# A change to a kernel

A Trainium2 kernel in raw Bass. Each change is traced through the code before it is run; then its result is given, and at the end why.

## The inputs

From the reference program:

~~~python
D_MODEL = 2048
BATCH = 1
SEQ = 512
DEPTH = 2
N_EVEN = (DEPTH + 1) // 2
N_ODD = DEPTH // 2
RMS_EPS = 1e-6
DA_HEADS = 8
DA_QK_DIM = 64
DA_V_DIM = 2 * DA_QK_DIM
DA_WIDTH = DA_HEADS * DA_V_DIM
DA_QK_WIDTH = DA_HEADS * 2 * DA_QK_DIM
DA_QBLOCK = 128
GD_HEADS = 8
GD_DK = 128
GD_DV = 128
GD_WIDTH = GD_HEADS * GD_DV
GD_QKV = 2 * GD_HEADS * GD_DK + GD_WIDTH
GD_CONV = 4
GD_CHUNK = 64
EVEN_MIX = DA_WIDTH + GD_WIDTH
EV_A_END = 2 * DA_QK_WIDTH + 2 * DA_WIDTH
EV_SPLITS = (DA_QK_WIDTH, 2 * DA_QK_WIDTH, 2 * DA_QK_WIDTH + DA_WIDTH, EV_A_END, EV_A_END + GD_QKV, EV_A_END + GD_QKV + GD_WIDTH, EV_A_END + GD_QKV + GD_WIDTH + GD_HEADS)
EVEN_IN = EV_A_END + GD_QKV + GD_WIDTH + 2 * GD_HEADS
SW_HEADS = 32
SW_KV_HEADS = 4
SW_GROUP = SW_HEADS // SW_KV_HEADS
SW_HEAD_DIM = 64
SW_WIDTH = SW_HEADS * SW_HEAD_DIM
SW_KV_WIDTH = SW_KV_HEADS * SW_HEAD_DIM
SW_WINDOW = 128
ODD_SPLITS = (SW_WIDTH, SW_WIDTH + SW_KV_WIDTH, SW_WIDTH + 2 * SW_KV_WIDTH)
def setup_inputs(seed: int = 0) -> dict:
    key = jax.random.key(seed)
    ks = jax.random.split(key, 21)
    f32 = jnp.float32
    d = D_MODEL
    def nrm(k, shape, s):
        return jax.random.normal(k, shape, f32) * s
    dt = jnp.exp(jax.random.uniform(ks[14], (N_EVEN, GD_HEADS), f32, math.log(1e-3), math.log(1e-1)))
    return {
        'x': nrm(ks[0], (BATCH, SEQ, d), 1.0),
        'c': nrm(ks[1], (BATCH, d), 1.0),
        'norm_w': 1.0 + nrm(ks[2], (DEPTH, d), 0.02),
        'ada_w': nrm(ks[3], (DEPTH, d, 3 * d), 0.5 * d ** -0.5),
        'ada_b': nrm(ks[4], (DEPTH, 3 * d), 0.02),
        'ev_w_in': nrm(ks[5], (N_EVEN, d, EVEN_IN), d ** -0.5),
        'ev_w_out': nrm(ks[6], (N_EVEN, EVEN_MIX, d), EVEN_MIX ** -0.5),
        'ev_lam_q1': nrm(ks[7], (N_EVEN, DA_QK_DIM), 0.1),
        'ev_lam_k1': nrm(ks[8], (N_EVEN, DA_QK_DIM), 0.1),
        'ev_lam_q2': nrm(ks[9], (N_EVEN, DA_QK_DIM), 0.1),
        'ev_lam_k2': nrm(ks[10], (N_EVEN, DA_QK_DIM), 0.1),
        'ev_diff_norm': 1.0 + nrm(ks[11], (N_EVEN, DA_V_DIM), 0.02),
        'ev_conv_w': nrm(ks[12], (N_EVEN, GD_CONV, GD_QKV), GD_CONV ** -0.5),
        'ev_A_log': jnp.log(jax.random.uniform(ks[13], (N_EVEN, GD_HEADS), f32, 1.0, 16.0)),
        'ev_dt_bias': dt + jnp.log(-jnp.expm1(-dt)),
        'ev_delta_norm': 1.0 + nrm(ks[15], (N_EVEN, GD_DV), 0.02),
        'od_w_in': nrm(ks[16], (N_ODD, d, ODD_IN), d ** -0.5),
        'od_w_out': nrm(ks[17], (N_ODD, SW_WIDTH, d), SW_WIDTH ** -0.5),
        'od_sinks': nrm(ks[18], (N_ODD, SW_HEADS), 0.5),
        'final_norm_w': 1.0 + nrm(ks[19], (d,), 0.02),
    }
def setup_inputs(seed=0):
    import zlib
    import numpy as np
    out = dict(_drawn_inputs(seed))
    spreads = {}
    factors = {'norm_w': 8.0,
     'ada_b': 3.316,
     'ev_lam_q1': 64.0,
     'ev_lam_k1': 64.0,
     'ev_lam_q2': 8.0,
     'ev_lam_k2': 8.0,
     'ev_diff_norm': 8.0,
     'ev_A_log': 3.03,
     'ev_delta_norm': 8.0,
     'od_sinks': 64.0,
     'final_norm_w': 8.382}
    for name, (base, spread) in spreads.items():
        noise = np.random.default_rng([zlib.crc32(name.encode()), seed]).standard_normal(out[name].shape)
        drawn = base * np.exp(spread * noise) if base else spread * noise
        out[name] = jnp.asarray(drawn.astype(out[name].dtype))
    for name, factor in factors.items():
        out[name] = (out[name] * factor).astype(out[name].dtype)
    return out
~~~

## The kernel

This version passes the check below. Parts that the changes do not touch are left out, as marked.

~~~python
from contextlib import ExitStack
import numpy as np
import concourse.bass as bass
from concourse import mybir
F32 = mybir.dt.float32
F32R = mybir.dt.float32r
ALU = mybir.AluOpType
ACT = mybir.ActivationFunctionType
AX = mybir.AxisListType.X
P = 128
D = 2048
T = 512
KC = D // P
# ... lines 14 to 18 left out
NH0 = 8
# ... lines 20 to 33 left out
NG1 = 4
GH = 8
SLOTS = 8
# ... lines 37 to 77 left out
def build(nc, t, debug=None):
    ctx = ExitStack()
    with ctx:
# ... lines 81 to 145 left out
        S = sb("S", [P, P], where=l0)
# ... lines 147 to 194 left out
        both = [sb(f"both{i}", [P, T], where=l1) for i in range(2)]
# ... lines 196 to 205 left out
        psum = ctx.enter_context(nc.psum_tensor("psum", [P, 8, 512], F32))
        bank = [psum[:, i, :] for i in range(8)]
        PJ = bank[0:2]
        SA0, SA1, TR, OA, GO, GW = bank[2:8]
# ... lines 210 to 240 left out
        ada_sum = sem("ada_sum")
        ada_out = sem("ada_out")
# ... lines 243 to 334 left out
        t1_ok = sem("t1_ok")
# ... lines 336 to 339 left out
        tr1_ok = sem("tr1_ok")
        ev1_ok = sem("ev1_ok")
        pv1_ok = sem("pv1_ok")
        y1_ok = sem("y1_ok")
# ... lines 344 to 364 left out
        B_OUT0, B_L1 = NH0, NH0 + 4
# ... lines 366 to 393 left out
            if n < 2:
                return ((ba_sb, 1), (silu_ok, 1))[n]
            h, c = STREAM0[n - 2]
            return ((raw_in, 4 * h + 1), (raw_in, 4 * h + 2), (raw_in, 4 * h + 3), (silu_ok, silu_n(h, "z3")),
                    (aqk_ok, 2 * h + 1), (aqk_ok, 2 * h + 2), (raw_in, 4 * h + 4), (silu_ok, silu_n(h, "z7")))[c]
        WSUB, WDN, LAMA, LAMB, LEPS, LAM, OEPS = 0, 1, 2, 3, 4, 5, 24
        C_NORM, C_FIN, C_DIFF, C_DELTA = 16, 48, 64, 65
        LATE = [k for k in range(KC) if k % NH0 < NH0 - 1] + [KC - 1, NH0 - 1]
        DA_S, DA_B, DA_C, DA_T = (0, 0, 0, 13), (0, 5, 8, 13), (4, 7, 12, 15), (8, 8, 13, 18)
        LAST_S, LAST_C, LAST_T = (-2, 0, 3, 4), (0, 2, 4, 6), (2, 4, 7, 8)
        LAST_HI, LAST_LO = {1: 3, 4: 4, 6: 5, 8: 6}, {1: 3, 4: 4, 7: 5, 9: 6}
        LAST_W = (0, 3, 5, 7)
        LAST_ADA = 10
        DA_S_AT = (0, P, 0, 0)
        DA_BANKS = ((SA0, SA1), (SA0, SA1), (OA[:, P:4 * P], TR), (SA0, SA1))
        SLOT_VALUES, LAST_VALUES, LAST_SUMS = 19, 9, 11
        SCAN = ((None, 59, 61), (63, 65, 67), (68, 70, 72), (73, 75, 77))
        LAST_SCAN = ((None, 58, 60), (61, 63, 64), (65, 67, 68), (69, 71, 73))
        I0 = 32
        INV = {1: (34, 36, 39), 2: (42, 44, 47), 3: (50, 52)}
        both_parts = lambda t: t[:, 0:2 * P].rearrange("p (a c) -> p a c", a=2)
        L1_T = [[(16 * w + 19, 16 * w + 19) for w in range(3)] + [(65, 68)] for g in range(NG1)]
        L1_V = [[16 * w + 25 for w in range(3)] + [73] for g in range(NG1)]
        L1_T[-1][3], L1_V[-1][3] = (66, 67), 69
        KV_SPLIT = {4: 3}
        SC1 = ((SA0, SA1), (GW, OA))
# ... lines 420 to 425 stand in the diff
            return {s: left.get(s, []) + own.get(s, []) for s in {*left, *own}}
        def head_col(ap, h):
            return ap[:, :, bass.ds(h, 1)]
        def in_piece(n, q):
            if PIECES[n] in SPARE:
                return (*in_ada, *in_xr)[q], 16 * SPARE[PIECES[n]]
            return in_ada_p[q], 16 * sum(p not in SPARE for p in PIECES[:n + 1])
        IN_BASE = 16 * len(SPARE)
        def piece_cols(n):
            h = PIECES[n][1]
            return slice(0, ADA_W) if h is None else slice(256 * h, 256 * h + 256)
        def piece_w(n, q, j):
            e, h = PIECES[n]
            return ada_q[q][:, j * ADA_W:(j + 1) * ADA_W] if h is None else ada_q[q][:, h * 1024 + j * 256:h * 1024 + j * 256 + 256]
        block = ctx.enter_context(nc.Block())
        @block.sync
        def _(sp):
            sp.dma_start(params[:], t["params"]).then_inc(in_par, 16)
            for q in range(4):
                sp.dma_start(res[:, q * 4 * T:(q + 1) * 4 * T], t["x_t"][q]).then_inc(in_x[q], 16)
            def load_w(it, m, n0):
                if it * m + n0 < 2:
                    sp.wait_ge(wle_ok, 7 + n0)
                wait(sp, w_lo_ok, it * (4 * m) + 4 * (n0 - 1))
                sp.dma_start(w_raw[w_ring(n0)][:], w_pack[bass.ds(it * m + n0, 1), :, :].rearrange("a p c -> (a p) c"))\
                    .then_inc(in_w[w_ring(n0)], 16)
            def first_ada(n, q):
                (e, h), before = PIECES[n], LAST_PIECE.get(PIECES[n][0] - 1, -1)
# ... lines 454 to 462 left out
            for q in range(4):
                first_ada(0, q)
            early_w(0)
            for q in range(4):
                first_ada(1, q)
            first_ada(2, 0)
            for n in range(2, len(PIECES)):
                e, h = PIECES[n]
                first_ada(n, 1)
                if h != 1:
                    early_w(e)
                first_ada(n, 2)
                first_ada(n, 3)
                if n + 1 < len(PIECES):
                    first_ada(n + 1, 0)
            sp.dma_start(lamv[:], t["lam"]).then_inc(in_const, 16)
            sp.dma_start(sums[:], t["consts2"]).then_inc(in_const, 16)
            sp.dma_start(const[:], t["consts0"]).then_inc(in_const, 16)
            load_w(0, 0, 0)
            load_w(0, 0, 1)
            sp.wait_ge(ada_p_used, P_USED[-1])
            sp.wait_ge(ade_used, D_USED[-1])
            def ada_pair(n):
                wait(sp, ada_used, 2 * n - 2)
                sp.dma_start(ada_t[:, n % 2 * 2 * ADA_W:(n % 2 + 1) * 2 * ADA_W], ada_late[n]).then_inc(in_ada[n % 2], 16)
            def head_loads(h):
# ... lines 489 to 495 stand in the diff
                        sp.wait_ge(g_spilled, 16)
                    if c == 5 and h < NH0 - 1:
                        sp.wait_ge(qg_ok, h + 1)
                        sp.dma_start(gB[:], g_spill[h + 1:h + 2, :].to_broadcast([P, T])).then_inc(in_g, 16)
            for h in range(NH0):
                head_loads(h)
            def out_loads(i, n0, nxt, xr_, base):
                for c in range(2):
                    wait(sp, res_ok, i * 2 + (base + c - 1))
                    n = 2 * i + c
                    sp.dma_start(xr_[c][:, 0:T], x_spill[n] if base else t["x_t"][n // 4, :, n % 4 * T:n % 4 * T + T])\
                        .then_inc(in_xr[c], 16)
                    if n > 0 and (nxt or n < KC - 2):
                        load_w(i, 2, n0 + c + 2)
                    if not base and n > 0:
                        ada_pair(8 * B_OUT0 + 2 * n)
                        ada_pair(8 * B_OUT0 + 2 * n + 1)
            def out_stores(i):
                for c in range(2):
                    sp.wait_ge(res_ok, i * 2 + (c + 1))
                    sp.dma_start(x_spill[bass.ds(i * 2 + c, 1), :, :].rearrange("a p t -> (a p) t"),
                                 res[:, bass.ds(i * (2 * T) + c * T, T)]).then_inc(spilled, 16)
            load_w(0, 2, N_OUT0 + 1)
            for n in range(2):
                ada_pair(8 * B_OUT0 + n)
            load_w(0, 2, N_OUT0 + 2)
# ... lines 522 to 538 left out
            def group_loads(g):
                for c in range(1, 9):
# ... lines 541 to 546 left out
                    ada_pair(8 * (B_L1 + g) + c - 1)
            group_loads(0)
            for g in range(1, NG1):
# ... lines 550 to 553 left out
            sp.wait_ge(y1_ok, 4 * NG1)
# ... lines 555 to 569 left out
        def _(pe):
# ... lines 571 to 593 left out
            EARLY = [PJ[0], PJ[1], SA0, SA1, TR, GO, OA]
# ... lines 595 to 625 left out
            for i, k in enumerate(DIRECT):
                pe.wait_ge(sq_ok, k + 1)
                mm(OA, ones, hh[i % 2][:], start=(i == 0), stop=False).then_inc(ss_d, 1)
# ... lines 629 to 632 left out
            mm(OA, ones, sqx[:], start=False, stop=True).then_inc(ss_k, 1)
# ... lines 634 to 670 left out
            def gates_sums():
                pe.wait_ge(gates_ok, 1)
                g_all = gate_g[:].rearrange("p t h -> p (t h)")
                for j, m in enumerate((con("tri"), sums[:, 0:P], sums[:, P:2 * P], ones, sums[:, 2 * P:3 * P])):
                    mm(OA[:, 32 * j:32 * j + 32], m, g_all, start=True, stop=True)
# ... lines 676 to 789 left out
            def scan_b(h, c):
                cc = slice(c * P, c * P + P)
                pe.wait_ge(vn_ok, h * 4 + c + 1)
                if c > 0:
                    mm(GO[:, cc], S[:], qg[:, cc], start=True, stop=False)
                ins = mm(GO[:, cc], vnew[:], qkd[:, c, :], start=(c == 0), stop=True)
# ... lines 796 to 804 left out
            def scores(h, b):
                if b == 0:
                    pe.wait_ge(aqk_ok, h * 2 + 2)
                    pe.wait_ge(off_ok[3], h + 1)
                elif b == 2 and h < NH0 - 1:
                    pe.wait_ge(vtok_ok, h + 1)
                    if h == 0:
                        pe.wait_ge(gates_ok, 2)
                    wait(pe, dy_ok, h)
                elif b > 1 or h == NH0 - 1:
                    pe.wait_ge(da_t, h * 8 + 2 * b)
                    if h < NH0 - 1:
                        pe.wait_ge(ATev_ok, h * 4 + 2)
                E, a = P * (b + 1), DA_S_AT[b] if h < NH0 - 1 else 0
                for m, dst in enumerate(DA_BANKS[b] if h < NH0 - 1 else (SA0, SA1)):
                    mm(dst[:, a:a + E], aq[R[m], b * P:b * P + P], ak[R[m], 0:E], start=True, stop=True).then_inc(sc_ok, 1)
# ... lines 821 to 830 left out
            def values(h):
                pe.wait_ge(ATev_ok, h * 4 + 4)
                pe.wait_ge(ada_out, h + 1)
                for b in range(TT):
                    for j in range(b + 1):
                        a = (b * (b + 1) // 2 + j) * P
                        ins = mm(OA[:, b * P:b * P + P], vtok[:, j, :], AT[:, a:a + P], start=(j == 0), stop=(j == b))
                ins.then_inc(pv_ok, 1)
            def ada_stage(b, out):
                pe.wait_ge(ada_used, 16 * (b + 1))
                wait(pe, ada_out, b)
                for j in range(4):
                    for q in range(4):
                        ins = mm(out[Q[q], j:j + 1], ada_acc[:, j * P + 32 * q:j * P + 32 * q + 32], ones[:, 0:1], start=True, stop=True,
                                 tile_position=(0, 32 * q))
                ins.then_inc(ada_sum, 1)
            def head_ada(h):
                if h == 0:
                    pe.wait_ge(gates_ok, 2)
                else:
                    pe.wait_ge(dy_ok, h)
                ada_stage(h, OA)
            def scan_stages(h, st, first):
                for c, slots in enumerate(LAST_SCAN if h == NH0 - 1 else SCAN):
                    for slot, product in zip(slots, (scan_a, solve, scan_b)):
                        if slot is not None and slot // (8 * SLOTS) == first // (8 * SLOTS):
                            st.setdefault(slot - first, []).append(lambda c=c, product=product: product(h, c))
            def tail_stages(h):
                st = {}
                scan_stages(h, st, 8 * SLOTS)
                for b in range(TT):
                    last = h == NH0 - 1
# ... lines 863 to 870 stand in the diff
                st = {24: [g_rows] if h == 0 else [],
# ... lines 872 to 879 stand in the diff
                        st.setdefault(slot, []).append(lambda l=l, product=product: product(h, l))
                st[INV[2][2]].append(lambda: v_tokens(h))
                if h < NH0 - 1:
# ... lines 883 to 888 stand in the diff
                if before is not None:
                    for s, fs in tail_stages(before).items():
                        st[s] = fs + st.get(s, [])
                else:
                    st.update({8: [gates_turn], 18: [gates_sums]})
# ... lines 894 to 900 stand in the diff
                    p = proj_part(h, s)
                    if p is not None:
                        n = AT0[h, 0] + p // SLOTS
                        proj_slot(n, 0, 0, p % SLOTS, bank_out(n) if p % SLOTS == 0 else None,
                                  done=half0_ok if h == NH0 - 1 and s == 8 * SLOTS - 5 else None)
            head(0)
            for h in range(1, NH0):
                head(h, h - 1)
            tail = tail_stages(NH0 - 1)
            tail[LAST_SUMS] = [lambda: norm_sums(NH0 - 1)]
            for s in range(2 * SLOTS - 1):
                for f in tail.get(s, []):
                    f()
                if s >= 1:
                    c = (s - 1) % 2
                    proj_slot(N_OUT0 + c, 0, 0, (s - 1) // 2, bank_out(N_OUT0 + c),
                              first=KC, order=LATE)
            def row_sums(stage, osq_):
                pe.wait_ge(acc_ok, (KC - 2) * (stage + 1))
                mm(TR, ones, (sqa0, sqa1)[stage][:], start=True, stop=False)
                if stage == 0:
                    ada_stage(B_OUT0 + 3, OA)
                pe.wait_ge(osq_ok, KC * (stage + 1))
                mm(TR, ones, osq_[1][:], start=False, stop=True).then_inc(oss_ok, 1)
            def out_chunks(i, n0, base, first, last, osq_):
                for c in range(2):
                    if first:
                        proj_slot(n0 + c, 2, i, SLOTS - 1, first=KC, order=LATE)
                    else:
                        for s in range(SLOTS):
                            proj_slot(n0 + c, 2, i, s, (res_ok, i * 2 + (base + c - 1)))
                            if s == 1 and c == 0 and i % 2 == 0:
                                ada_stage(B_OUT0 + i // 2 - 1, OA)
                if last:
# ... lines 935 to 961 left out
                    proj_slot(N_KV + c, 0, 0, s, (kvf_ok, c - 1))
            pe.wait_ge(kvf_ok, 3)
            for i in range(TT):
                ins = nc.tensor.transpose(GO[:, i * P:i * P + P], kv_f[:, i * P:i * P + P], ident)
            ins.then_inc(vup_ok, 1)
            def v_second():
                pe.wait_ge(kvf_ok, 4)
                pe.wait_ge(vall_ok, 1)
                for i in range(TT):
                    ins = nc.tensor.transpose(GO[:, i * P:i * P + P], kv_f[:, i * P:i * P + P], ident)
                ins.then_inc(vup_ok, 1)
            def scores1(g, w):
                if w == 0:
                    pe.wait_ge(in_kv, g * 32 + 48)
                    pe.wait_ge(sc_zero, 4)
                pe.wait_ge(q1_ok, g * 4 + w + 1)
                wait(pe, t1_ok, 16 * g + 4 * w)
                wait(pe, ev1_ok, g * GH + 2 * w)
                for n in range(4):
                    for half_ in range(2):
                        q0, k0 = n * P + 64 * half_, n % 2 * 256 + 64 * half_
                        for r in range(2):
                            ins = mm(SC1[n // 2][r][R[half_], k0:k0 + 192], q1[R[r], w * T + q0:w * T + q0 + 64],
                                     kcur[R[r], q0:q0 + 192], start=True, stop=True, tile_position=(64 * r, 64 * half_))
                    if n % 2 == 1:
                        ins.then_inc(s1_ok, 1)
# ... lines 988 to 995 stand in the diff
                    ins = nc.tensor.transpose((TR, OA)[u % 2][:, n * P:n * P + P], pr[u % 2][:, n * P:n * P + P], ident)
                ins.then_inc(tr1_ok, 1)
            def values1(g, w):
                if w == 0:
                    pe.wait_ge(vcur_ok, g + 1)
# ... lines 1001 to 1006 stand in the diff
                        for r in range(2):
                            mm(out[R[r], n * 64:n * 64 + 64], vcur[:, n, :] if half_ or n == 0 else vmix[:, n - 1, :],
                               prT[r][:, q0:q0 + 64], start=(n == 0), stop=False)
                for n in range(1, 4):
                    for half_, out in enumerate((GO, TR)):
                        q0 = n * P + 64 * half_
                        for r in range(2):
                            ins = mm(out[R[r], n * 64:n * 64 + 64], vcur[R[half_], n - 1, :], prT[r][R[half_], T + q0:T + q0 + 64],
# ... lines 1015 to 1022 stand in the diff
                    st.setdefault(L1_T[g][w][0], []).append(lambda w=w: turn1(g, 2 * w))
# ... lines 1024 to 1030 stand in the diff
                for s in range(8 * SLOTS):
                    for f in st.get(s, []):
                        f()
                    c, free = s // SLOTS, None
                    if s % SLOTS == 0:
                        free = ((q1_ok, z1_ok)[c % 2], g * 4 + c // 2)
                        if g == 0 and c < 2:
                            free = (kvf_ok, 3 + c)
                    proj_slot(N_L1 + c, 8, g, s % SLOTS, free, done=half_ok if g == NG1 - 1 and s == 8 * SLOTS - 5 else None)
            group(0)
            for g in range(1, NG1):
                group(g, g - 1)
            tail = merged({}, group_stages(NG1 - 1))
            for s in range(SLOTS - 1):
                for f in tail.get(s, []):
                    f()
                for c, part in TAIL1[s]:
                    proj_slot(N_OUT1 + c, 0, 0, part, ((q1_ok, z1_ok)[c], 4 * NG1), first=3 * KC)
            def last_chunks(i, first):
                for c in range(2):
                    if first:
                        for s in range(SLOTS - 1 - c, SLOTS):
                            proj_slot(N_OUT1 + c, 2, i, s, first=3 * KC)
                    else:
                        for s in range(SLOTS):
                            proj_slot(N_OUT1 + c, 2, i, s, (res_ok, i * 2 + (KC + c - 1)))
# ... lines 1057 to 1073 left out
            def part_sum(p, c):
                t0, t1 = PARTS[p]
                if c == 0:
                    pe.wait_ge(acc_ok, 2 * KC - 5)
                    mm((TR, OA)[p][:, t0:t1], ones, sqa1[:, t0:t1], start=True, stop=False)
                pe.wait_ge(sq_part, 2 * p + c + 1)
                ins = mm((TR, OA)[p][:, t0:t1], ones, osq2[c][:, t0:t1], start=False, stop=(c == 1))
# ... lines 1081 to 1097 left out
        def _(act):
# ... lines 1099 to 1130 left out
            rstd(rstd0[:], OA, 1.0 / D).then_inc(rstd_ok, 1)
# ... lines 1132 to 1149 left out
            for h, (buf, bank_) in enumerate(zip(hh + sq + [sqx, rstd0], (PJ[1], SA0, SA1, TR, GO, OA))):
# ... lines 1151 to 1157 left out
            def gates_b():
                act.wait_ge(gsteps, 3)
                for j, dst in ((1, c_kg), (2, c_kd)):
                    f(dst[:].rearrange("p t h -> p (t h)"), OA[:, 32 * j:32 * j + 32], ACT.Exp)
                f(egl[:].rearrange("p t h -> p (t h)"), OA[:, 96:128], ACT.Exp).then_inc(gsteps_a, 1)
# ... lines 1163 to 1220 left out
            def scan_stages(h, st, first):
                for c, slots in enumerate(LAST_SCAN if h == NH0 - 1 else SCAN):
                    if slots[1] // (8 * SLOTS) == first // (8 * SLOTS):
                        st.setdefault(slots[1] - first, []).append(lambda c=c: new_values(h, c))
# ... lines 1225 to 1241 left out
            def rule_square(h):
                act.wait_ge(so_ok, h * 4 + 4)
                f(tA[:], GO, ACT.Square).then_inc(gsq_ok, 1)
            def att_square(h):
                act.wait_ge(pv_ok, h + 1)
                f(pa[1][:], OA, ACT.Square).then_inc(dsq_ok, 1)
# ... lines 1248 to 1258 left out
            def tail_stages(h):
                st = {}
                for b in range(TT):
                    last = h == NH0 - 1
                    if not last or b > 0:
                        st.setdefault((LAST_S if last else DA_B)[b] + 1, []).append(lambda b=b: exps(h, b))
                    if last or b > 1:
                        st.setdefault((LAST_T if last else DA_T)[b], []).append(lambda b=b: turn_copy(h, b))
                    elif b == 1:
                        st.setdefault(DA_T[1], []).append(lambda: turn_copy_two(h))
                scan_stages(h, st, 8 * SLOTS)
                st.setdefault(9 if last else 18, []).append(lambda: rule_square(h))
                st.setdefault(LAST_VALUES if last else SLOT_VALUES, []).append(lambda: att_square(h))
                st.setdefault(LAST_VALUES + 1 if last else 20, []).append(lambda: sums_hi(h))
                return st
            def head_stages(h):
# ... lines 1275 to 1283 left out
                for l in (1, 2):
                    st.setdefault(INV[l][0], []).append(lambda l=l: y_whole(h, l))
                st.setdefault(INV[3][0], []).append(lambda: y_copy(h))
# ... lines 1287 to 1291 left out
            def head(h, before=None):
                st = head_stages(h)
                st[23] = [lambda: nc.scalar.preload_act_table_set("natural_log_exp_and_others"), lambda: k_root(h)]
                if before is not None:
                    st[24] = [lambda: norm_rstd(before)] + st[24]
                    for s, fs in tail_stages(before).items():
                        st[s] = fs + st.get(s, [])
# ... lines 1299 to 1301 left out
                for s in range(NC0 * SLOTS):
                    for g in st.get(s, []):
# ... lines 1304 to 1325 left out
            for s in range(max(tail) + 1):
                for g in tail.get(s, []):
# ... lines 1328 to 1390 left out
            def group_stages(g):
                st = {}
                for w in range(4):
                    st.setdefault(16 * w + 12, []).append(lambda w=w: exps1(g, 2 * w))
                    st.setdefault(16 * w + 13, []).append(lambda w=w: exps1(g, 2 * w + 1))
                return st
            def group(g, before=None):
                st = merged(group_stages(g), group_stages(before) if before is not None else {})
                for s in range(8 * SLOTS):
                    if s % SLOTS == 0 and s > 0:
                        (z1_tanh if s // SLOTS % 2 == 0 else q1_copy)(g, (s // SLOTS - 1) // 2)
                    if g == NG1 - 1 and s == 8 * SLOTS - 3:
                        act.wait_ge(half_ok, 1)
                        split_y1(range(0, 2))
                    for h in st.get(s, []):
                        h()
                    if g == NG1 - 1 and s >= 7 * SLOTS:
# ... lines 1408 to 1411 left out
                if g == NG1 - 1:
                    split_y1(range(2, 4))
                z1_tanh(g, 3)
            def split_y1(ks):
                for k in ks:
                    act.wait_ge(y1_ok, k + 1)
                    f(mov_hi[:, k * T:k * T + T], res[:, k * T:k * T + T], ACT.Copy).then_inc(hi_ok, 1)
            group(0)
            for g in range(1, NG1):
# ... lines 1421 to 1437 left out
            for p, (t0, t1) in enumerate(PARTS):
# ... lines 1439 to 1445 left out
                step(f(rs2[0][:, t0:t1], (TR, OA)[p][:, t0:t1], ACT.Ln, scale=1.0 / D, bias=EPS))
                f(GO[:, t0:t1], rs2[0][:, t0:t1], ACT.Exp, scale=-0.5).then_inc(frs_ok[0], 1)
                f(rs2[1][:, t0:t1], rs2[0][:, t0:t1], ACT.Exp, scale=-0.5).then_inc(frs_ok[1], 1)
        @block.vector
        def _(dve):
# ... lines 1451 to 1472 left out
            def ada_next(b, kk):
                dve.wait_ge(in_ada[kk // 2 % 2], IN_BASE + 64 * b + 16 * (kk // 4 + 1))
                if kk > 0:
                    dve.wait_ge(ada_used, 16 * b + kk)
                else:
                    wait(dve, ada_sum, b)
                ada_tile(kk)
            def ada_finish(b, out):
                dve.wait_ge(ada_sum, b + 1)
                c = slice(ADA_AT[b], ADA_AT[b] + 4)
                V.tensor_tensor(mod[:, c], out[:, 0:4], ada_b[:, c], ALU.add).then_inc(ada_out, 1)
# ... lines 1484 to 1501 left out
            def early_ada(n, q):
                e, acc = PIECES[n][0], ada_acc_of(PIECES[n][0])[:, piece_cols(n)]
                if q == 0:
                    dve.wait_ge(silu_c_ok, 1)
                    wait(dve, ada_col, LAST_PIECE.get(e - 2, -1) + 1)
# ... lines 1507 to 1551 left out
            for n, (e, h) in enumerate(PIECES):
# ... lines 1553 to 1559 left out
                if UNITS[n][0] == 0:
                    wait(dve, ada_col, LAST_PIECE.get(e - 2, -1) + 1)
# ... lines 1562 to 1585 left out
            for h, (buf, bank_) in enumerate(zip(hh + sq + [sqx, rstd0], (PJ[1], SA0, SA1, TR, GO, OA))):
# ... lines 1587 to 1607 left out
            def gates_c():
                dve.wait_ge(gsum, 1)
                flat = lambda ap: ap[:].rearrange("p t h -> p (t h)")
                V.tensor_copy(flat(gc), OA[:, 0:32])
                V.tensor_copy(kd[0:NH0, :], TR[0:NH0, :]).then_inc(grow_ok, 1)
                V.tensor_copy(flat(first_sum), OA[:, 128:160]).then_inc(gsteps, 1)
# ... lines 1614 to 1776 left out
                    if m == 0 and (b > 1 or h == NH0 - 1 and b > 0):
                        dve.wait_ge(at_ok, h * 4 + (b if pb is pa and h < NH0 - 1 else b - 1))
                    V.scalar_tensor_tensor(out=pb[m][:, plane_cols(h, b)], in0=con("dist0")[:, T - E:T],
                                           scalar=con("slope0")[:, bass.ds(h, 1)], in1=src[:, a:a + E],
                                           op0=ALU.mult, op1=ALU.subtract).then_inc(da_t, 1)
                for m in range(2):
                    dve.wait_ge(da_t, h * 8 + (2 * b + m + 1))
                    V.tensor_reduce(s_[:, m:m + 1], pb[m][:, plane_cols(h, b)], AX, ALU.min).then_inc(da_m, 1)
            def combine(h, b):
                E = plane_cols(h, b)
                dve.wait_ge(da_p, h * 8 + (2 * b + 2))
                pb, s_ = plane(h, b)
                step(V.reciprocal(s_[:, 4:6], s_[:, 2:4]))
                step(V.tensor_tensor(s_[:, 6:8], s_[:, 4:6], small[:, LAMA:LAMB + 1], ALU.mult))
                step(V.tensor_scalar(pb[0][:, E], pb[0][:, E], s_[:, 6:7], None, ALU.mult))
                V.scalar_tensor_tensor(out=pb[0][:, E], in0=pb[1][:, E], scalar=s_[:, 7:8], in1=pb[0][:, E],
                                       op0=ALU.mult, op1=ALU.add).then_inc(da_a, 1)
            def scan_stages(h, st, first):
                for c, (a, _, b) in enumerate(LAST_SCAN if h == NH0 - 1 else SCAN):
                    if c > 0 and a // (8 * SLOTS) == first // (8 * SLOTS):
                        st.setdefault(a - first, []).append(lambda c=c: right_side(h, c))
                    if c < TT - 1 and b // (8 * SLOTS) == first // (8 * SLOTS):
                        st.setdefault(b - first, []).append(lambda c=c: new_state(h, c))
            def tail_stages(h):
                st = {}
                scan_stages(h, st, 8 * SLOTS)
# ... lines 1803 to 1810 stand in the diff
                st.setdefault(LAST_VALUES if last else 19, []).insert(0, lambda: sums_in(h))
                st.setdefault(LAST_VALUES + 1 if last else 21, []).append(lambda: sums_lo(h))
                st.setdefault(29, []).append(lambda: gated(h, OA, pa[1], WSUB, 0, drn_ok, dy_ok))
                return st
            def head_stages(h):
                st = {10: [lambda: conv(h, 0, (0, 1))], 12: [lambda: conv(h, 0, (2, 3))], 14: [lambda: conv_silu(h, 0)],
                      16: [lambda: conv(h, 1, (0, 1))], 17: [lambda: conv(h, 1, (2, 3))], 19: [lambda: conv_silu(h, 1)],
                      23: [lambda: k_sums(h)],
                      27: [lambda: kk_decay(h)], 34: [lambda: qk_decay(h)], 35: [lambda: q_decay(h)],
                      39: [lambda: k_scaled(h)], 43: [lambda: corner_beta(h)], 33: [lambda: z_silu(h, 3)] if h >= N_EARLY else [],
                      37: [lambda: conv(h, 2, (0, 1))], 41: [lambda: conv(h, 2, (2, 3))], 45: [lambda: conv_silu(h, 2)],
                      I0: [lambda: inverse_start(h)],
                      I0 + 24: [lambda: across(h)],}
                scan_stages(h, st, 0)
                if h == 0:
                    st.update({20: [lambda: spread_g(h)], 25: [lambda: decay_exponents(h)]})
                else:
                    st[20] = [lambda: decay_exponents(h)]
                for l in (1, 2):
# ... lines 1830 to 1835 stand in the diff
                if before is not None:
                    for s, fs in tail_stages(before).items():
                        st[s] = fs + st.get(s, [])
                else:
                    for slot, stage in ((9, gates_a), (12, gates_b), (19, gates_c), (21, gates_d)):
                        st[slot] = [stage] + st.get(slot, [])
# ... lines 1842 to 1849 stand in the diff
                        split_y(1)
                    p = proj_part(h, s)
                    if p is not None and p % 2 == 1:
                        split_lo(AT0[h, 0] + p // SLOTS + 1, 0, 0, p % SLOTS // 2)
# ... lines 1854 to 1860 stand in the diff
                    split_y(5)
            head(0)
            for h in range(1, NH0):
                head(h, h - 1)
            tail = tail_stages(NH0 - 1)
            def ada_four(n):
                for kk in range(n % 4 * 4, n % 4 * 4 + 4):
                    ada_next(B_OUT0 + n // 4, kk)
            for s in range(max(tail) + 1):
                for g in tail.get(s, []):
                    g()
                if s == LAST_ADA:
                    ada_four(0)
                if s in LAST_LO:
                    split_y(2 * LAST_LO[s])
                    split_y(2 * LAST_LO[s] + 1)
                if s in LAST_W:
                    split_lo(N_OUT0 + 1, 0, 0, LAST_W.index(s))
            split_y(KC - 2)
            split_y(KC - 1)
            def add_square(n, base, osq_):
                seen = (KC - 2) * (base // KC)
                dve.wait_ge(osq_ok, base + n + 1)
                if n >= 2:
                    dve.wait_ge(acc_ok, seen + n - 1)
                acc = (sqa0, sqa1)[base // KC]
                V.tensor_tensor(acc[:], acc[:], osq_[n % 2][:], ALU.add).then_inc(acc_ok, 1)
            def out_chunks(i, n0, base, xr_, xbase, gate, osq_, last_n=False, after=None, split=False):
                for c in range(2):
# ... lines 1890 to 1895 left out
                    if base == 0:
                        if n % 4 == 0 and n > 0:
                            ada_finish(B_OUT0 + n // 4 - 1, OA)
# ... lines 1899 to 1916 left out
            ada_finish(B_OUT0 + 3, OA)
# ... lines 1918 to 1921 left out
            dve.wait_ge(ada_out, B_OUT0 + 4)
# ... lines 1923 to 1933 left out
            V.tensor_copy(vall[:, :, 0:P], tile4(GO)).then_inc(vall_ok, 1)
            for out in (SA0, SA1, GW, OA):
                V.memset(out, 0.0).then_inc(sc_zero, 1)
            dve.wait_ge(spilled, 16 * 16)
            def v_second():
                dve.wait_ge(vup_ok, 2)
                step(V.tensor_copy(vall[:, :, P:2 * P], tile4(GO)))
# ... lines 1941 to 1945 left out
            def biased1(g, w, hf):
                dve.wait_ge(s1_ok, 8 * g + 2 * w + hf + 1)
                for r in range(2):
                    if g + w + hf > 0:
                        dve.wait_ge(mn1_ok, 16 * g + 4 * w + 2 * hf - 1 + r)
                    V.scalar_tensor_tensor(out=both[r][:], in0=dist1[:, hf * 512:hf * 512 + 512],
                                           scalar=con("slope1")[:, g * GH + 2 * w + r:g * GH + 2 * w + r + 1],
                                           in1=SC1[hf][r], op0=ALU.mult, op1=ALU.subtract).then_inc(t1_ok, 1)
                if hf == 0:
                    wait(dve, tr1_ok, GH * g + 2 * w)
                for r in range(2):
                    dve.wait_ge(t1_ok, 16 * g + 4 * w + 2 * hf + r + 1)
# ... lines 1958 to 1960 left out
            def turn1_parts(g, u):
# ... lines 1962 to 1964 left out
                for j in range(2):
                    part = dist1[:, 1024 + j * P:1024 + j * P + P].unsqueeze(1).to_broadcast([P, 4, P])
                    ins = V.tensor_tensor(tile4(prT[u % 2][:, j * T:j * T + T]), tile4((TR, OA)[u % 2]), part, ALU.mult)
# ... lines 1968 to 1977 left out
                step(V.tensor_tensor(s_[:, 4:8], s_[:, 4:8], s_[:, 8:12], ALU.add))
                step(V.reciprocal(s_[:, 12:16], s_[:, 4:8]))
                V.tensor_tensor(blk(pr[u % 2][:]), blk(pr[u % 2][:]),
                                s_[:, 12:16].unsqueeze(2).to_broadcast([P, 4, P]), ALU.mult).then_inc(r1_ok, 1)
            def gated1(g, w):
                dve.wait_ge(pv1_ok, g * 4 + w + 1)
                dve.wait_ge(z1_ok, g * 4 + w + 1)
                y = res[:, bass.ds(g * (4 * T) + w * T, T)].rearrange("p (n a c) -> p n a c", n=4, a=2)
                for half_, out in enumerate((GO, TR)):
                    ins = V.scalar_tensor_tensor(out=y[:, :, half_, :], in0=out[:, 0:256].rearrange("p (n c) -> p n c", n=4), scalar=0.5,
                                                 in1=y[:, :, half_, :], op0=ALU.mult, op1=ALU.mult)
                ins.then_inc(y1_ok, 1)
            def v_group(g):
                own = vall[:, :, bass.ds(g * 64, 64)]
                V.tensor_copy(vmix[R[0]], own[R[0], 1:4, :])
                V.tensor_copy(vmix[R[1]], own[R[1], 0:3, :])
                V.tensor_copy(vcur[:], own).then_inc(vcur_ok, 1)
            def group_stages(g):
                st = {14: [lambda: v_group(g)]}
                for w in range(4):
                    st.setdefault(L1_T[g][w][0], []).append(lambda w=w: turn1_parts(g, 2 * w))
                    st.setdefault(L1_T[g][w][1], []).append(lambda w=w: turn1_parts(g, 2 * w + 1))
                    st.setdefault(L1_V[g][w], []).append(lambda w=w: gated1(g, w))
                    st.setdefault(16 * w + 9, []).append(lambda w=w: biased1(g, w, 0))
                    st.setdefault(16 * w + 10, []).append(lambda w=w: biased1(g, w, 1))
                    st.setdefault(16 * w + 11, []).append(lambda w=w: maxima1(g, w, 0))
# ... lines 2004 to 2010 stand in the diff
                for s in range(8 * SLOTS):
                    if s % (2 * SLOTS) == 0 and s > 0:
                        z1_silu(g, s // (2 * SLOTS) - 1)
                    if g == NG1 - 1 and s == 8 * SLOTS - 1:
                        split_lo(N_OUT1, 0, 0, 3)
                        split_y1(range(0, 2))
                    for h in st.get(s, []):
                        h()
                    if g == NG1 - 1 and s == 8 * SLOTS - 1:
                        split_y1(range(2, 4))
                    elif s % 2 == 1:
                        split_lo(N_L1 + s // SLOTS + 1, 8, g, s % SLOTS // 2)
                    if s % 16 in L1_ADA:
                        ada_next(B_L1 + g, s // 16 * 4 + L1_ADA.index(s % 16))
                z1_silu(g, 3)
            def split_y1(ks):
                for k in ks:
                    dve.wait_ge(hi_ok, 3 * KC + k + 1)
                    V.tensor_tensor(mov_lo[:, k * T:k * T + T], res[:, k * T:k * T + T],
                                    mov_hi[:, k * T:k * T + T].bitcast(F32), ALU.subtract).then_inc(lo_ok, 1)
            group(0)
            for g in range(1, NG1):
                group(g, g - 1)
            split_lo(N_OUT1 + 1, 0, 0, 0)
            split_y1(range(4, 6))
            normalize1(NG1 - 1, 7)
            split_y1(range(6, 8))
            split_lo(N_OUT1 + 1, 0, 0, 1)
            split_y1(range(8, 10))
            turn1_parts(NG1 - 1, 6)
            ada_finish(B_L1 + NG1 - 1, OA)
            split_lo(N_OUT1 + 1, 0, 0, 2)
            split_y1(range(10, 12))
            turn1_parts(NG1 - 1, 7)
            split_y1(range(12, 14))
            split_lo(N_OUT1 + 1, 0, 0, 3)
            split_y1(range(14, 15))
            gated1(NG1 - 1, 3)
            split_y1(range(15, 16))
            dve.wait_ge(ada_out, 16)
            out_chunks(0, N_OUT1, KC, xr2, 8 * 16, 80, osq2, split=True)
            for i in range(6):
                out_chunks(i + 1, N_OUT1, KC, xr2, 8 * 16, 80, osq2)
            for q in range(4):
                split_lo(N_OUT1 + KC - 1, 0, 0, q)
            add_square(KC - 3, KC, osq2)
            for p, (t0, t1) in enumerate(PARTS):
                for c in range(2):
                    k = KC - 2 + c
                    dve.wait_ge(part_ok, 2 * p + c + 1)
                    dve.wait_ge(in_xr[c], 16 * 16 + IN_BASE)
                    V.scalar_tensor_tensor(out=res[:, k * T + t0:k * T + t1], in0=PJ[w_ring(N_OUT1 + k)][:, t0:t1],
                                           scalar=mod[:, 80 + k:80 + k + 1], in1=xr2[c][:, t0:t1],
                                           op0=ALU.mult, op1=ALU.add).then_inc(res_part, 1)
                dve.wait_ge(frs_ok[0], p + 1)
                for n in range(N_POOL, KC):
                    V.scalar_tensor_tensor(out=out_part(p, n, n + 1), in0=res[:, n * T + t0:n * T + t1],
                                           scalar=cols[:, C_FIN + n:C_FIN + n + 1], in1=GO[:, t0:t1],
                                           op0=ALU.mult, op1=ALU.mult).then_inc(fo_ok, 1)
        @block.gpsimd
# ... lines 2071 to 2086 left out
def packed_weights(w_in0, w_out0, w_in1, w_out1):
# ... lines 2088 to 2090 left out
    cols += [(w_in1, g * 512 + c // 2 * P + c % 2 * (D + 512)) for g in range(NG1) for c in range(8)]
# ... lines 2092 to 2123 left out
~~~

## The check

Each version is built for the chip and then run in the instruction-level simulator with its race detector on. The run must end, and the outputs must be finite and agree with the reference within bounds. A version can fail by a data race, a semaphore race, a deadlock, NaN or inf, wrong values, a read of memory that it has not written, or a refusal by the build. The simulator fills memory that was never written with NaN and refuses most reads of bytes that still belong to an earlier tile.

## Change 1, to the kernel above

~~~diff
--- before.py
+++ after.py
@@ -420,6 +420,8 @@
         TAIL1 = [((0, 0), (0, 1))] + [((1, n), (0, n + 2)) for n in range(5)] + [((1, 5),)]
         SPLIT1 = [range(4, 6), range(6, 8), range(8, 10), range(10, 12), range(12, 14), range(14, 15), range(15, 16)]
         L1_ADA = (2, 4, 5, 6)
+        ADA_STEP = 3
+        PAIRS_AT = {0: (0,), 1: (1,), 2: (2, 3), 3: (4,), 4: (5,), 5: (6, 7)}
         def merged(own, before):
             left = {s - 8 * SLOTS: fs for s, fs in before.items() if s >= 8 * SLOTS}
             own = {s: fs for s, fs in own.items() if s < 8 * SLOTS}
@@ -489,7 +491,8 @@
                 for c in range(NC0):
                     if (h, c) in AT0 and not (c == 0 and h == 0):
                         load_w(0, 0, AT0[h, c] + 1)
-                    ada_pair(8 * h + c)
+                    for n in PAIRS_AT.get(c, ()):
+                        ada_pair(8 * h + n)
                     if c == 3 and h == 0:
                         sp.wait_ge(grow_ok, 1)
                         sp.dma_start(g_spill[:, :], kd[0:NH0, :]).then_inc(g_spilled, 16)
@@ -863,8 +866,6 @@
                     if not last or b > 0:
                         st.setdefault((LAST_S if last else DA_S)[b], []).append(lambda b=b: scores(h, b))
                     st.setdefault((LAST_T if last else DA_T)[b], []).append(lambda b=b: turn(h, b))
-                if not last:
-                    st[0].append(lambda: head_ada(h))
                 st.setdefault(LAST_VALUES if last else SLOT_VALUES, []).append(lambda: values(h))
                 return st
             def head_stages(h):
@@ -872,8 +873,6 @@
                       22: [lambda: k_tokens(h)], 26: [lambda: kk_products(h)],
                       I0 + 22: [lambda: across_y(h)], I0 + 24: [lambda: across_z(h)],
                       60: [lambda: av_tokens(h)] if h == NH0 - 1 else []}
-                if h == NH0 - 1:
-                    st[62] = [lambda: head_ada(h)]
                 scan_stages(h, st, 0)
                 for l in (1, 2):
                     for slot, product in zip(INV[l], (inverse_y, inverse_z, inverse_u)):
@@ -883,6 +882,7 @@
                     st[SCAN[0][1]].append(lambda: av_tokens(h))
                 st.setdefault(INV[3][0], []).append(lambda: last_y(h))
                 st.setdefault(INV[3][1], []).append(lambda: last_z(h))
+                st[INV[3][1]].append(lambda: head_ada(h))
                 return st
             def head(h, before=None):
                 st = head_stages(h)
@@ -894,7 +894,7 @@
                 if before is not None:
                     st[22].append(lambda: norm_sums(before))
                 if h == NH0 - 1:
-                    st[8 * SLOTS + LAST_S[0]].append(lambda: scores(h, 0))
+                    st.setdefault(8 * SLOTS + LAST_S[0], []).append(lambda: scores(h, 0))
                 for s in range(NC0 * SLOTS):
                     for f in st.get(s, []):
                         f()
@@ -988,8 +988,6 @@
             def turn1(g, u):
                 pe.wait_ge(r1_ok, g * GH + u + 1)
                 wait(pe, ev1_ok, g * GH + u - 1)
-                if u == 7:
-                    pe.wait_ge(ada_out, B_L1 + g + 1)
                 if u % 2 == 0:
                     wait(pe, y1_ok, g * 4 + u // 2)
                 for n in range(4):
@@ -1001,6 +999,8 @@
                 pe.wait_ge(ev1_ok, g * GH + 2 * w + 2)
                 if w > 0 or g > 0:
                     pe.wait_ge(y1_ok, g * 4 + w)
+                if w == 3:
+                    pe.wait_ge(ada_out, B_L1 + g + 1)
                 for n in range(4):
                     for half_, out in enumerate((GO, TR)):
                         q0 = n * P + 64 * half_
@@ -1015,8 +1015,8 @@
                                      start=False, stop=(n == 3), tile_position=(64 * half_, 64 * r))
                 ins.then_inc(pv1_ok, 1)
             def ada1(g):
-                pe.wait_ge(t1_ok, 16 * g + 16)
-                ada_stage(B_L1 + g, OA)
+                pe.wait_ge(y1_ok, g * 4 + 2)
+                ada_stage(B_L1 + g, GO[:, 2 * P:2 * P + 4])
             def group_stages(g):
                 st = {}
                 for w in range(4):
@@ -1024,7 +1024,7 @@
                     st.setdefault(L1_T[g][w][1], []).append(lambda w=w: turn1(g, 2 * w + 1))
                     st.setdefault(L1_V[g][w], []).append(lambda w=w: values1(g, w))
                     st.setdefault(16 * w + 9, []).append(lambda w=w: scores1(g, w))
-                st[L1_T[g][3][0]].append(lambda: ada1(g))
+                st[L1_V[g][2]].insert(0, lambda: ada1(g))
                 return st
             def group(g, before=None):
                 st = merged(group_stages(g), group_stages(before) if before is not None else {66: [v_second]})
@@ -1803,8 +1803,6 @@
                 last = h == NH0 - 1
                 for b in range(1 if last else 0, TT):
                     st.setdefault((LAST_S if last else DA_B)[b], []).append(lambda b=b: biased(h, b))
-                if not last:
-                    st[0].append(lambda: ada_finish(h, OA))
                 for b in range(TT):
                     st.setdefault((LAST_C if last else DA_C)[b], []).append(lambda b=b: combine(h, b))
                 st.setdefault(25, []).append(lambda: gated(h, GO, tA, WDN, NH0, grn_ok, gy_ok))
@@ -1830,6 +1828,7 @@
                     for slot, work in zip(INV[l], (y_turn, w_and_turn, inverse_level)):
                         st[slot] = [lambda l=l, work=work: work(h, l)] + st.get(slot, [])
                 st.setdefault(INV[3][1], []).append(lambda: inverse_level(h, 3))
+                st.setdefault(INV[3][1] + 1, []).append(lambda: ada_finish(h, OA))
                 return st
             def head(h, before=None):
                 st = head_stages(h)
@@ -1842,8 +1841,8 @@
                 for s in range(NC0 * SLOTS):
                     for g in st.get(s, []):
                         g()
-                    if s % 4 == 0:
-                        ada_next(h, s // 4)
+                    if s % ADA_STEP == 0 and s < KC * ADA_STEP:
+                        ada_next(h, s // ADA_STEP)
                     if h == NH0 - 1 and s == 8 * SLOTS - 2:
                         biased(h, 0)
                         split_y(0)
@@ -1854,7 +1853,6 @@
                 if h == NH0 - 1:
                     split_y(2)
                     split_y(3)
-                    ada_finish(h, OA)
                 z_silu(h, 7)
                 if h == NH0 - 1:
                     split_y(4)
@@ -2004,7 +2002,7 @@
                     st.setdefault(16 * w + 12, []).append(lambda w=w: maxima1(g, w, 1))
                     st.setdefault(16 * w + 15, []).append(lambda w=w: normalize1(g, 2 * w))
                     st.setdefault(16 * w + 16, []).append(lambda w=w: normalize1(g, 2 * w + 1))
-                st[L1_T[g][3][0]].append(lambda: ada_finish(B_L1 + g, OA))
+                st.setdefault(L1_V[g][2] + 3, []).append(lambda: ada_finish(B_L1 + g, GO[:, 2 * P:2 * P + 4]))
                 return st
             def group(g, before=None):
                 st = merged(group_stages(g), group_stages(before) if before is not None else {66: [v_second]})
~~~

### Trace

1. The hunks in order.
 - Constants: adds `ADA_STEP = 3` and `PAIRS_AT`, which spreads pairs 0..7 over chunks 0..5.
 - sync `head_loads`: `ada_pair(8 * h + n)` for the n of `PAIRS_AT`; touches `ada_t`, `in_ada`.
 - PE `tail_stages`: drops `head_ada` at slot 0.
 - PE `head_stages`: drops slot 62 for the last head and adds `head_ada(h)` at `INV[3][1]` = 52, bank OA, `ada_sum`.
 - PE `head`: `setdefault` for slot 62.
 - PE `turn1`: drops the `ada_out` wait for u == 7. `values1`: gains it for w == 3.
 - PE `ada1`: waits `y1_ok`, output `GO[:, 256:260]`, moved to the front of slot `L1_V[g][2]` = 57.
 - DVE layer 0: `ada_finish(h, OA)` leaves tail slot 0 and the end of the last head, and goes to slot 53; tiles run every 3 slots.
 - DVE layer 1 `group_stages`: `ada_finish(B_L1 + g, GO[:, 2 * P:2 * P + 4])` at slot 60.

2. Do the pairs cover each tile once? `PAIRS_AT` gives 0, 1, 2-3, 4, 5, 6-7: eight pairs in order. Tiles run at s = 0, 3, ..., 45, which is 16 tiles. Tile kk waits `in_ada[kk // 2 % 2]` at `IN_BASE + 64*b + 16*(kk//4+1)`; kk = 0 takes pair 0, kk = 7 pair 3 (second on parity 1), kk = 15 pair 7 (fourth on parity 1). The counts match.

3. Can the earlier pairs block the sync queue for ever? `ada_pair(n)` waits `ada_used` at 2n-2, the last tile of pair n-2. In head 0, pair 3 needs 4 tiles (tile 3, slot 9), pair 4 needs 6 (slot 15), pair 7 needs 12 (tile 11, slot 33). Their first readers are tile 6 at slot 18, tile 8 at slot 24 and tile 14 at slot 42. The weight load before pair 4 waits for `w_lo_ok` of chunks up to the one whose low parts finish near slot 7; before pair 6 it is near slot 23, and tile 12 is at slot 36. `grow_ok` comes after pair 4 and is raised at slot 19. The mapping in `proj_part` is left out, but no printed wait closes a cycle. Reusing a half of `ada_t` is ordered by the same `ada_used` wait.

4. Layer 0, PE slot 52. `ada_stage` waits `ada_used` 16(h+1), met by tile 15 at slot 45, and `ada_out` h, met by the preceding head's slot 53. For h > 0, `dy_ok` h follows `gated` at slot 29, the last printed DVE reader of OA. DVE slot 53 waits `ada_sum` h+1, produced by PE slot 52. No cycle. `ada_next(h+1, 0)` waits `ada_sum` h+1, so `ada_acc` is read before it is restarted.

5. Does another product use OA between slots 47 and 56? The banks of `last_z`, `across_y`, `v_tokens` and `inverse_level` are in left-out lines. This stays open and carries no weight.

6. Is OA free of `ada_finish` before `scores(h, 2)` at the next head's slot 8? `scan_stages` places DVE `right_side` at 63 and 68, after slot 53, and `values(h)` waits `ada_out` h+1 explicitly. The exact wait inside `solve` is left out, but the finish now comes eleven slots sooner than before in DVE program order. Nothing printed is weakened.

7. Dictionary keys: PE slot 52 has a list from `last_z` before the append; `st[L1_V[g][2]]` exists before `insert`; slot 62 uses `setdefault`. No key error.

8. Layer 1 on GO. The tiles run at s % 16 in (2, 4, 5, 6), so kk = 15 is at s = 54, before PE slot 57. `ada1(g)` waits `y1_ok` 4g+2, raised by `gated1(g, 1)` after its GO read. The stage writes columns 256..259; `values1` writes n*64..n*64+63, columns 0..255. Does a start flag spoil the ada columns? The Trainium skill's PSUM page states that such a matmul clears written-bits over the bank's quadrants, not data, so the four sums survive `values1(g, 2)`. They were each single-matmul results, so no accumulation is lost.

9. Does DVE read GO beside a PE write? At slot 57 `gated1(g, 2)` waits `pv1_ok` 4g+3, which follows `values1(g, 2)`; slot 60 then reads GO. The next GO write is `values1(g, 3)`, which now waits `ada_out` B_L1+g+1. For g = 0 that is 13, for g = 3 it is 16. The new GO placement is ordered.

10. Who still pairs ada with OA in layer 1? `turn1` lost `if u == 7: pe.wait_ge(ada_out, B_L1 + g + 1)`, justified only if no finish reads OA there. The last group's DVE tail is written by hand, not from `group_stages`, and the diff has no hunk on it:
 `turn1_parts(NG1 - 1, 6)`
 `ada_finish(B_L1 + NG1 - 1, OA)`
 `split_lo(N_OUT1 + 1, 0, 0, 2)`
Formerly group 3's scheduled finish was at slot 66, never reached in DVE's 64-slot loop, so this line was its only execution. Now slot 60 is below 64 and runs inside `group(3)`, and the old line runs too. B_L1+3 = 15 is finished twice: `ada_out` goes to 16 at slot 60, then to 17.

11. What orders the second finish? It waits `ada_sum` 16, already met since PE slot 57 of group 3. It then reads `OA[:, 0:4]`. On PE, tail slot 2 (66-64) is turn 6 into TR; slot 3 (67-64) is `turn1(3, 7)`, transposing into `(TR, OA)[1]` = OA, columns 0..511. Its waits are `r1_ok` 3*8+8 = 32, raised by `normalize1(NG1 - 1, 7)`, which DVE runs before `turn1_parts(NG1 - 1, 6)`; and `ev1_ok` 24+6 = 30, for the evacuation of u = 5. Both can be met before DVE issues the second finish. The removed `ada_out` 16 wait was the order; even if it had stayed, slot 60 would meet it.

12. Is there an order the other way, from transpose to read? DVE has passed only what `turn1_parts(3, 6)` waits for, turn 6's completion. The u = 7 evacuation comes three DVE work items later. So PE's write of OA and DVE's read of `OA[:, 0:4]` are unordered both ways: same bank, same partitions, same columns. The PSUM page names a TensorE write against a VectorE access of one bank and quadrant as a collision.

13. What would the value be? The ada sums of b = 15 are not in OA; that bank holds score or transposed probability data. `V.tensor_tensor(mod[:, c], out[:, 0:4], ada_b[:, c], ...)` replaces four good `mod` columns, so wrong gates would follow in the last output chunks as well. `dve.wait_ge(ada_out, 16)` is satisfied, so nothing hangs.

14. Ranking. The stale `ada_finish(B_L1 + NG1 - 1, OA)` against the u = 7 transposes is an unordered pair on every schedule, and the race detector meets it during the run. Wrong `mod` columns would show only when the outputs are compared. The layer 0 OA use is open but would also be a race. The forecast is a data race on bank OA in the tail of the last group.

Verdict before the run: it fails with a data race (chance of passing: 3 in 100).

### Result

The version failed with a data race.

~~~text
PsumBankConflict: PSUM bank conflict (core 0): DVE READ(psum) and the earlier PE WRITE(psum) both use PSUM bank 5, partitions 0-31, and nothing orders them: the earlier instruction is PE instruction #8420 and engine DVE is only synchronized with PE instructions through #8404.
Prior Instruction I-10707 :  PE Matmult out=[dt.float32@psum_set+2944:[[4096, 128], [1, 128]]] in=[dt.float32@const_set:[[1068, 128], [1, 128]], dt.float32@pr1_set+384:[[512, 128], [1, 128]]] start_tensor_calc=True stop_tensor_calc=True is_transpose=True tile_size=(128, 128) tile_position=(0, 0)  update:S[tr1_ok]++1
Current Instruction I-18757 : DVE TensorTensor wait:S[ada_sum]>=16 out=[dt.float32@mod_set+92:[[96, 128], [1, 4]]] in=[dt.float32@psum_set+2560:[[4096, 128], [1, 4]], dt.float32@params_set+254:[[306, 128], [1, 4]]] op=AluOpType.add  update:S[ada_out]++1
~~~

## Trying a fix

Steps 10 to 12 found it: I-18757 is the stale `ada_finish(B_L1 + NG1 - 1, OA)`, reading offset 2560, bank 5; I-10707, at 2944, is the u = 7 transpose for n = 3. The repair removes that second finish, since slot 60 already finishes stage 15 from `GO`.

~~~diff
--- before.py
+++ after.py
@@ -2037,5 +2037,4 @@
             split_y1(range(8, 10))
             turn1_parts(NG1 - 1, 6)
-            ada_finish(B_L1 + NG1 - 1, OA)
             split_lo(N_OUT1 + 1, 0, 0, 2)
             split_y1(range(10, 12))
~~~

Stage 15 is then finished once, at slot 60, and `ada_out` ends at 16, the count that `values1(3, 3)` and `dve.wait_ge(ada_out, 16)` ask for. No printed wait needs 17. The tail's `OA` reads that remain are those of `turn1_parts`. What stays open is the layer 0 use of `OA` at slot 52, where left-out lines could spoil values; the run got past it without a reported race, so a pass is likely. Chance of passing: 92 in 100.

The patched version passed the check.

The pass confirms that stage 15 needs no finish in the tail; the patched version was not run on a chip. The patch cures the fault, adds no wait and gives up no part of the change. The printed lines show no other leftover finish to mend. In the forecast, "`OA` reads that remain" holds for DVE only: ACT later reads `(TR, OA)[p][:, t0:t1]`. No hunk was tested alone.

## Why change 1 failed

The rule is that a VectorE read of PSUM needs an order against every TensorE write to the same bank and 32-partition quadrant. Before the change `if u == 7: pe.wait_ge(ada_out, B_L1 + g + 1)` held the transpose until the tail's finish had read the sums.

A chip would go wrong too: the Trainium skill's PSUM page calls such a pair, when it meets in one bank and quadrant at the same time, a collision with wrong data, and even without overlap in time the call would overwrite `mod` with non-ada data.

The trace in hindsight. The forecast was right. Step 10 decided it by finding the leftover call, and steps 11 and 12 showed that nothing orders it with the u = 7 transpose. Step 6 has a wrong slot: `DA_S = (0, 0, 0, 13)` puts `scores(h, 2)` at the next head's slot 0, while slot 8 is that of DVE's `biased(h, 2)` in `DA_B`; the forecast does not rest on it. The step's argument falls with the slot: PE issues `scores(h, 2)` before the first `solve` that follows a `right_side`, at slot 65. Nor does the sooner finish prove anything, because before the change `scores(h, 2)` came ahead of `head_ada` on PE and now comes after it. What orders the finish before `scores(h, 2)` rests on lines left out. Steps 3, 5 and 6 left doubts on lines left out (`proj_part`, the banks of `last_z` and its neighbours, the wait in `solve`). The patched version keeps those placements and passes, which settles them for the simulator only. The trace named wrong `mod` columns as a second effect of the same call; the patched version no longer makes that call.

To carry over. When a change moves a stage to an earlier slot and another bank, search for hand-unrolled tail copies of that stage, since a stage whose scheduled call formerly lay beyond the loop's last slot may now run twice, without the wait that was removed along with the move.
